# A change to a kernel

A Trainium2 kernel in Tile. Each change is traced through the code before it is run; then its result is given, and at the end why.

## The inputs

From the reference program:

~~~python
D_MODEL = 1024
BATCH = 1
SEQ = 512
DEPTH = 1
DEC_BATCH = 1
DEC_SEQ = 256
PAST_LEN = 128
N_META = 16
NORM_EPS = 1e-6
SSM_WIDTH = D_MODEL // 2
SSM_GROUP = 16
SSM_GROUPS = SSM_WIDTH // SSM_GROUP
SSM_STATE = 64
SSM_DT_MIN = 1e-3
SSM_DT_MAX = 1e-1
RET_HEADS = 4
RET_QK_DIM = 128
RET_V_DIM = 2 * RET_QK_DIM
RET_QK_WIDTH = RET_HEADS * RET_QK_DIM
RET_V_WIDTH = RET_HEADS * RET_V_DIM
RET_CHUNK = 128
ROPE_BASE = 10000.0
D_FF = ((-(-8 * D_MODEL // 3) + 255) // 256) * 256
IN_SPLITS = (SSM_WIDTH, RET_QK_WIDTH, RET_QK_WIDTH, RET_V_WIDTH, RET_V_WIDTH, D_MODEL, D_MODEL)
IN_WIDTH = sum(IN_SPLITS)
IN_SPLIT_POINTS = tuple(sum(IN_SPLITS[:i + 1]) for i in range(len(IN_SPLITS) - 1))
kernel_name = "hybrid_s5_retention_encoder"
_drawn_inputs = setup_inputs
def setup_inputs(seed: int = 0) -> dict:
    key = jax.random.key(seed)
    ks = jax.random.split(key, 24)
    f32 = jnp.float32
    def normal(k, shape):
        return jax.random.normal(k, shape, f32)
    def dense(k, fan_in, fan_out):
        return normal(k, (DEPTH, fan_in, fan_out)) * fan_in ** -0.5
    def gain(k, shape):
        return 1.0 + 0.02 * normal(k, shape)
    ssm_shape = (DEPTH, 2, SSM_GROUPS, SSM_STATE)
    b_shape = (DEPTH, 2, SSM_GROUPS, SSM_STATE, SSM_GROUP)
    c_shape = (DEPTH, 2, SSM_GROUPS, SSM_GROUP, SSM_STATE)
    n_idx = jnp.arange(SSM_STATE, dtype=f32)
    heads = jnp.arange(RET_HEADS, dtype=f32)
    decay_init = jnp.log(2.0 ** (5.0 + heads) - 1.0)
    return {
        "x_prompt": normal(ks[0], (BATCH, SEQ, D_MODEL)),
        "x_sample": normal(ks[1], (DEC_BATCH, DEC_SEQ, D_MODEL)),
        "meta_tokens": 0.5 * normal(ks[2], (N_META, D_MODEL)),
        "norm_mix_g": gain(ks[3], (DEPTH, D_MODEL)),
        "w_in": dense(ks[4], D_MODEL, IN_WIDTH),
        "ssm_lam_re": -0.5 + 0.01 * normal(ks[5], ssm_shape),
        "ssm_lam_im": jnp.pi * n_idx + 0.01 * normal(ks[6], ssm_shape),
        "ssm_log_step": jax.random.uniform(ks[7], (DEPTH, 2, SSM_GROUPS), f32,
                                           math.log(SSM_DT_MIN), math.log(SSM_DT_MAX)),
        "ssm_b_re": normal(ks[8], b_shape) * (2 * SSM_GROUP) ** -0.5,
        "ssm_b_im": normal(ks[9], b_shape) * (2 * SSM_GROUP) ** -0.5,
        "ssm_c_re": 0.5 * normal(ks[10], c_shape),
        "ssm_c_im": 0.5 * normal(ks[11], c_shape),
        "ssm_d": normal(ks[12], (DEPTH, SSM_WIDTH)),
        "w_ssm_glu": dense(ks[13], SSM_WIDTH, 2 * D_MODEL),
        "ret_decay_logit": decay_init + 0.01 * normal(ks[14], (DEPTH, 2, RET_HEADS)),
        "w_ret_out": dense(ks[15], RET_V_WIDTH, D_MODEL),
        "w_out": dense(ks[16], D_MODEL, D_MODEL),
        "norm_ffn_g": gain(ks[17], (DEPTH, D_MODEL)),
        "w_ffn_in": dense(ks[18], D_MODEL, 2 * D_FF),
        "w_ffn_out": dense(ks[19], D_FF, D_MODEL),
        "norm_final_g": gain(ks[20], (D_MODEL,)),
    }
def setup_inputs(seed=0):
    import zlib
    import numpy as np
    out = dict(_drawn_inputs(seed))
    spreads = {}
    factors = {'norm_mix_g': 3.965, 'ssm_lam_re': 8.0, 'norm_ffn_g': 4.087, 'norm_final_g': 2.958}
    for name, (base, spread) in spreads.items():
        noise = np.random.default_rng([zlib.crc32(name.encode()), seed]).standard_normal(out[name].shape)
        drawn = base * np.exp(spread * noise) if base else spread * noise
        out[name] = jnp.asarray(drawn.astype(out[name].dtype))
    for name, factor in factors.items():
        out[name] = (out[name] * factor).astype(out[name].dtype)
    return out
~~~

## The kernel

This version passes the check below. Parts that the changes do not touch are left out, as marked.

~~~python
import math
from collections import deque
import concourse.bass as bass
import concourse.tile as tile
from concourse import mybir
from concourse.masks import make_identity
F32 = mybir.dt.float32
F32R = mybir.dt.float32r
I32 = mybir.dt.int32
AF = mybir.ActivationFunctionType
ALU = mybir.AluOpType
PSUM = bass.MemoryType.PSUM
DRAM = bass.MemoryType.DRAM
D = 1024
NM = 16
SP = 512
SS = 256
NT = SP + SS
NA = NT + NM
KT = D // 128
H = 4
DV = 256
G = 32
DFF = 2816
KF = DFF // 128
EPS = 1e-6
MAGIC = 12582912.0
QSCALE = 128 ** -0.5
SPILL = 10
WR = 3
WH = 6
EARLY = (1, 2)
AH = 6
WARM = 24
NPLAIN = 20
NC = 3
# ... lines 37 to 46 stand in the diff
Y_T = (72, 3.91)
N0 = 11
def build(nc, tc, I, O):
    V = nc.vector
    A = nc.scalar
    P = nc.gpsimd
    T = nc.tensor
    def pool(name, bufs=1, side=None, space=None):
        kw = {}
        if space is not None:
            kw["space"] = space
        if side is not None:
            kw["side"] = side
        if space is not DRAM:
            kw["reuse_waits"] = "tile"
        return tc.tile_pool(name=name, bufs=bufs, **kw)
    def raw(t):
        return t.bitcast(F32)
    def mm3(out, l, r, start, stop):
        T.matmul(out, l[0], r[0], start=start, stop=False)
        T.matmul(out, l[0], r[1], start=False, stop=False)
        T.matmul(out, l[1], r[0], start=False, stop=stop)
    def mm(out, l, r, start=True, stop=True):
        T.matmul(out, l, r, start=start, stop=stop)
    def tt(e, out, a, b, op):
        e.tensor_tensor(out=out, in0=a, in1=b, op=op)
    def ts(e, out, a, s1, op0, s2=None, op1=None):
        if op1 is None:
            e.tensor_scalar(out=out, in0=a, scalar1=s1, scalar2=None, op0=op0)
        else:
            e.tensor_scalar(out=out, in0=a, scalar1=s1, scalar2=s2, op0=op0, op1=op1)
    def stt(out, a, s, b, op0, op1):
        V.scalar_tensor_tensor(out=out, in0=a, scalar=s, in1=b, op0=op0, op1=op1)
    def act(out, a, f, **kw):
        A.activation(out=out, in_=a, func=f, **kw)
    C3, C4 = P, P
    MUL, ADD, SUB = ALU.mult, ALU.add, ALU.subtract
    ctx = []
    def enter(cm):
        p = cm.__enter__()
        ctx.append(cm)
        return p
    def leave(cm):
        ctx.remove(cm)
        cm.__exit__(None, None, None)
    dr = enter(pool("dr", space=DRAM))
    uscr = dr.tile([512, 8, 99], F32, name="uscr")
    yscr = dr.tile([512, 8, 97], F32, name="yscr")
    kdscr = dr.tile([G, 16, 15, 16], F32, name="kdscr")
    fbscr = dr.tile([G // 4, 128, 2, 4, 128], F32, name="fbscr")
    kqscr = dr.tile([2 * H, 128, NA], F32, name="kqscr")
    vscr = dr.tile([H, 128, 6, DV], F32, name="vscr")
    vmscr = dr.tile([H, NM, DV], F32, name="vmscr")
    zscr = dr.tile([H, 128, 6, DV], F32, name="zscr")
    tabscr = dr.tile([H, 128, 6, 256], F32, name="tabscr")
    gascr = dr.tile([KT, 128, NT], F32, name="gascr")
    gbscr = dr.tile([KT, 128, NT], F32, name="gbscr")
    pp_cm = pool("pp", bufs=2, space=PSUM)
    pp = enter(pp_cm)
    p1_cm = pool("p1", bufs=4, space=PSUM)
    p1 = enter(p1_cm)
    def pair():
        return pp.tile([128, 2, 512], F32, name="pair", tag="pair")
    def single():
        return p1.tile([128, 512], F32, name="single", tag="single")
    cp = enter(pool("cp"))
    ident = cp.tile([128, 128], F32, name="ident")
    make_identity(nc, ident)
    mhalf = cp.tile([128, 8], F32, name="mhalf")
    P.memset(mhalf, -0.5)
    zero8 = cp.tile([128, 8], F32, name="zero8")
    P.memset(zero8, 0.0)
    wk = enter(pool("wk"))
    def load(src, p=None):
        if p is None:
            r = wk.tile([128, 1024], F32, name="wraw", tag="wraw", bufs=WR)
        else:
            r = p.tile([128, 1024], F32, name="wrax", tag="wrax")
        nc.sync.dma_start(out=r, in_=src)
        return r
# ... lines 127 to 158 left out
    gp = hp = ha = pb = None
# ... lines 160 to 168 left out
    def weights():
        for i in range(NPLAIN):
            yield from plain(i)
        for i in range(12):
            yield from units.pop(i) if i in units else pair_unit(i)
        for j in range(44, len(srcs)):
            yield from plain(j)
# ... lines 176 to 311 left out
    def s5_params():
# ... lines 313 to 317 left out
        yield from pexp(dt, G)
# ... lines 319 to 321 left out
        def magnitude():
            tt(V, mag, lr, dt, MUL)
            yield
            yield from pexp(mag, G)
        def angle():
# ... lines 327 to 330 left out
            yield from chain(
# ... lines 332 to 356 left out
            yield from together(sine(), cosine())
            for _ in range(2):
                s2, c2t = tmp(), tmp()
                yield from chain(
# ... lines 361 to 365 left out
        def denominator():
            yield from chain(
# ... lines 368 to 371 left out
        yield from together(angle(), magnitude(), denominator())
# ... lines 373 to 391 left out
        def inputs():
            t1, t2, t3, t4, cr, ci, nr = (tmp() for _ in range(7))
            ai = pw[:, 1, 1, :]
            yield from chain(
# ... lines 396 to 416 left out
        yield from together(inputs(), powers())
# ... lines 418 to 602 left out
    def e_lane():
        def transposed(e):
            et = s5.tile([128, 2, BK, 128], F32, name="et", tag="et", bufs=2)
            for ri in range(2):
                ps = single()
                for g in range(BK):
                    T.transpose(ps[:, g * 128:(g + 1) * 128],
                                e[ri][:, g, 1:9].rearrange("p t h -> p (t h)"), ident)
                act(et[:, ri].rearrange("p g c -> p (g c)"), ps, AF.Copy)
            return et
        es = {0: gbank(0, pwE, 0, Bb, False)}
        ets = {}
        yield
        es[1] = gbank(1, pwE, 0, Bb, False)
        ets[0] = transposed(es[0])
        V.memset(X[64:128, :, :, 0:2], 0.0)
        V.memset(X[64:128, :, :, 66:67], 0.0)
        yield
        for b in range(NB):
            if b + 2 < NB:
                es[b + 2] = gbank(b + 2, pwE, 0, Bb, False)
            if b + 1 < NB:
                ets[b + 1] = transposed(es.pop(b + 1))
            yield
            et = ets.pop(b)
            for g2 in range(BK // 2):
                ps = single()
                psv = ps[:, :396].rearrange("p (g r c) -> p r g c", g=2, r=2)
                for gg in range(2):
                    g = g2 * 2 + gg
                    for ri in range(2):
                        mm(psv[:, ri, gg], et[:, ri, g, :], Vt[:, b * BK + g, :])
                gs = slice(b * BK + g2 * 2, b * BK + g2 * 2 + 2)
                act(X[0:64, :, gs, :], psv[0:64], AF.Copy)
                act(X[64:128, :, gs, 2:66], psv[64:128, :, :, 65:1:-1], AF.Copy)
                V.tensor_copy(out=X[64:128, :, gs, 67:99], in_=psv[64:128, :, :, 98:66:-1])
            if b == NB - 3:
                late_params()
            yield
    def scan_lane():
        Xf = X.rearrange("p r g c -> p (r g) c")
        A8f = A8.rearrange("p k r g -> p k (r g)")
        def step(dst, src, nseq, parts):
            pr = s5.tile([128, 2, 2, 64], F32, name="prod", tag="prod", bufs=1)
            pv = pr[:parts, :nseq]
            sh = [parts, nseq, 2, 64]
            def seqs(s0):
                a = Xf[:parts, :, s0:s0 + 65 * (nseq - 1) + 1:65] if nseq > 1 else Xf[:parts, :, s0:s0 + 1]
                return a.rearrange("p x s -> p s x")
            tt(V, pv, seqs(src)[:, :, None, :].to_broadcast(sh),
               A8f[:parts, None].to_broadcast(sh), MUL)
            d = seqs(dst)
            tt(V, d, d, pv[:, :, 0, :], ADD)
            dv = (X[:parts, :, :, dst:dst + 65 * (nseq - 1) + 1:65] if nseq > 1
                  else X[:parts, :, :, dst:dst + 1])
            sw = pv[:, :, 1, :].rearrange("p s (r g) -> p s r g", r=2)[:, :, ::-1, :]
            tt(V, dv.rearrange("p r g s -> p s r g"), dv.rearrange("p r g s -> p s r g"), sw, ADD)
        step(1, 0, 1, 64)
        V.tensor_copy(out=X[0:64, :, :, 66:67], in_=X[0:64, :, :, 1:2])
        yield
        for i in range(63):
            step(2 + i, 1 + i, 2 if i < 31 else 1, 128)
            yield
    tabled = [0]
    def table_lane():
        bms = [s5t.tile([128, 2, BK, 48], F32, name=f"bm{i}") for i in range(2)]
        for bm in bms:
            P.memset(bm, 0.0)
        fs, kss = {}, {}
        for b in range(NB + 2):
            tabled[0] = b - 1
            if b < NB:
                gs = slice(b * BK, (b + 1) * BK)
                fs[b] = gbank(b, pwF, 1, Cc, True)
                bm = bms[b % 2]
                for ri in range(2):
                    act(bm[0:64, ri, :, 0:16], Bb[0:64, ri, gs], AF.Copy)
                    act(bm[64:128, ri, :, 16:32], Bb[64:128, ri, gs], AF.Copy)
                    act(bm[:, ri, :, 32:48], Bb[:, ri, gs], AF.Copy)
            if b > 1:
                gs = slice((b - 2) * BK, (b - 1) * BK)
                ks = kss.pop(b - 2)
                k0 = ks[32:48, :, 0, :]
                tt(V, k0, k0, Dg[32:48, :, gs].rearrange("p h g -> p g h"), ADD)
                kd = kdscr[gs].rearrange("g h l k -> h g l k")
                nc.sync.dma_start(out=kd[:, :, 0:7], in_=ks[16:32, :, 2:9])
                nc.sync.dma_start(out=kd[:, :, 7:8], in_=ks[32:48, :, 0:1])
                nc.sync.dma_start(out=kd[:, :, 8:15], in_=ks[0:16, :, 1:8])
            if 0 < b < NB + 1:
                f, bm = fs.pop(b - 1), bms[(b - 1) % 2]
                for ri in range(2):
                    nc.sync.dma_start(out=fbscr[b - 1, :, ri], in_=f[ri][:, :, 1:9].rearrange("p g t h -> p g (t h)"))
                ks = s5t.tile([48, BK, 9, 16], F32, name="ks", tag="ks", bufs=2)
                for g2 in range(BK // 2):
                    ps = single()
                    psv = ps[:48, :288].rearrange("p (g c) -> p g c", g=2)
                    for gg in range(2):
                        g = g2 * 2 + gg
                        for ri in range(2):
                            mm(psv[:, gg], bm[:, ri, g, :],
                               f[ri][:, g].rearrange("p t h -> p (t h)"), ri == 0, ri == 1)
                    act(ks[:, g2 * 2:g2 * 2 + 2].rearrange("p g j h -> p g (j h)"), psv, AF.Copy)
                kss[b - 1] = ks
            yield
    GK = 2 * math.sqrt(2 / math.pi)
    def y_lane():
        def tables(b):
            while tabled[0] <= b:
                next(lanes["s"])
# ... lines 712 to 734 left out
        for _ in lanes["r"]:
# ... lines 736 to 748 left out
                    mm(psv[:, g], fb[:, 0, g, :], sy[:, 0, g, :], False, False)
                    mm(psv[:, g], fb[:, 1, g, :], sy[:, 1, g, :], False, True)
                pss[b] = psv
                if b + 2 < NB:
                    fbs[b + 2] = load_f(b + 2)
                if b % 2 and b // 2 + 2 < NB // 2:
                    tgs[b // 2 + 2] = load_t(b // 2 + 2)
            if b > 0:
                c = b - 1
                psv = pss.pop(c)
                if c % 2 == 0:
                    yss[c // 2] = s5.tile([128, 2 * BK, 97], F32, name="ys", tag="ys", bufs=2)
                ys = yss[c // 2]
                t1 = s5.tile([128, BK, 97], F32, name="gt1", tag="tm", bufs=1)
                act(t1, psv, AF.Square)
                ts(V, t1, t1, 0.044715 * GK, MUL, GK, ADD)
                tt(V, t1, psv, t1, MUL)
                act(t1, t1, AF.Sigmoid)
                tt(V, ys[:, c % 2 * BK:(c % 2 + 1) * BK], psv, t1, MUL)
                if c % 2:
                    yv = yscr[64 * c - 64:64 * c + 64].rearrange("(g h) t c -> t h g c", h=16)
                    for t in range(8):
                        nc.sync.dma_start(out=yv[t], in_=ys[16 * t:16 * t + 16])
            yield
    def decay_params():
        e, nx = tmp(8), tmp(8)
        ts(V, nx, dlg, -1.0, MUL)
        yield
        tt(V, e, nx, dlg, ALU.min)
        yield
        yield from pexp(e, 8)
        z, zz, s, l = tmp(8), tmp(8), tmp(8), tmp(8)
        ts(V, z, e, 2.0, ADD)
        yield
        V.reciprocal(out=z, in_=z)
        yield
        tt(V, z, z, e, MUL)
        yield
        tt(V, zz, z, z, MUL)
        yield
        ts(V, s, zz, 1.0 / 17, MUL)
        yield
        for c in (15, 13, 11, 9, 7, 5, 3):
            stt(s, s, 1.0 / c, zz, ADD, MUL)
            yield
        ts(V, l, dlg, 0.0, ALU.min)
        yield
        stt(s, s, 1.0, z, ADD, MUL)
        yield
        stt(lgc, s, -2.0, l, MUL, ADD)
        yield
        lf, lb = lgc[:, 0:4], lgc[:, 4:8]
        for j, (src, c) in enumerate(((lf, 1.0), (lf, -1.0), (lf, 255.0), (lb, 1.0), (lb, -1.0), (lb, 256.0))):
            ts(V, dcols[:, j, :], src, c, MUL)
            yield
        act(carry, lf, AF.Exp, scale=256.0)
        act(wm, lf[:16], AF.Exp, scale=midx[:, 0:1])
    def ret_tables():
        def rt(tag):
            return s5.tile([128, 2, 256], F32, name="rt", tag=tag, bufs=2)
        for h in range(H):
            def dc(j):
                return dcols[:, j, h:h + 1]
            wq, wk_ = rt("ys"), rt("ys")
            act(wq[:, 0], jrow, AF.Exp, scale=dc(0), bias=dc(0))
            act(wq[:, 1], jrow, AF.Exp, scale=dc(4), bias=dc(5))
            yield
            act(wk_[:, 0], jrow, AF.Exp, scale=dc(1), bias=dc(2))
            act(wk_[:, 1], jrow, AF.Exp, scale=dc(3))
            nc.sync.dma_start(out=tabscr[h][:, 2:4], in_=wq)
            yield
            nc.sync.dma_start(out=tabscr[h][:, 4:6], in_=wk_)
            yield
            dm, dt_ = rt("tg"), rt("tg")
            ts(V, dm, rel, 0.0, ALU.max, dc(0), MUL)
            yield
            ts(V, dt_, rel, 0.0, ALU.min, dc(4), MUL)
            tt(V, dm, dm, dt_, ADD)
            yield
            act(dm, dm, AF.Exp)
# ... lines 829 to 837 stand in the diff
        return [x[:, KH[r], TH[c]] for x in n1]
    B11, B21, T1, T2, B22, T3, T4 = range(7)
    nops = {B11: quarter(0, 0), B21: quarter(1, 0), B22: quarter(1, 1), T1: quarter(0, 1)}
    def rsum(out, op, c, eng):
        hi, lo = (raw(x[:, c]) for x in nops[op])
        tt(eng, out, hi, lo, ADD)
    def n1_split(op, c, x, eng=V):
        hi, lo = nops[op]
        act(hi[:, c], x, AF.Copy)
        tt(eng, lo[:, c], x, raw(hi[:, c]), SUB)
    def sums_lane():
        for c in range(4):
            b11, b12, b22 = (tc_.tile([128, 384], F32, name=n, tag=n) for n in ("b11", "b12", "b22"))
            rsum(b12, T1, c, P)
            rsum(b22, B22, c, P)
            tt(P, b22, b22, b12, SUB)
            rsum(b11, B11, c, P)
            yield
            n1_split(T3, c, b22)
            tt(P, b11, b11, b22, ADD)
            hi, lo = (raw(x[:, c]) for x in nops[B21])
            tt(P, b12, hi, b11, SUB)
            tt(P, b12, b12, lo, ADD)
            yield
            n1_split(T2, c, b11)
            n1_split(T4, c, b12)
            yield
    dlg = s5.tile([128, 8], F32, name="dlg")
    midx = s5.tile([16, 1], F32, name="midx")
# ... lines 867 to 878 stand in the diff
        while events and events[0][0] <= clock[0] + 0.01:
            run_event(events.popleft()[1])
    cms = {}
    def run_event(name):
        nonlocal tn1, tc_
        if name == "free":
            for n in "es":
                for _ in lanes[n]:
                    pass
            leave(st_cm)
            leave(sp_cm)
            cms["tn"] = pool("tn1", side="right")
            tn1 = enter(cms["tn"])
            for op in (T4, T3, T2):
                nops[op] = [tn1.tile([128, 4, 384], F32R, name=f"n1t{op}{x}") for x in ("hi", "lo")]
            cms["tc"] = pool("tc", side="right")
            tc_ = enter(cms["tc"])
            lanes["c"] = sums_lane()
        else:
            next(lanes[name], None)
    tn1 = tc_ = None
    def bank():
        return pb.tile([128, 512], F32, name="bank", tag="bank")
    def small(name, bufs=1):
        return gp.tile([128, 384], F32, name=name, tag=name, bufs=bufs)
    def gate_pair(i, done):
        def prod(op):
            w = ws.next()
            ps = bank()[:, :384]
            for k in range(4):
                mm3(ps, [x[:, k * 128:(k + 1) * 128] for x in w], [x[:, k, :] for x in nops[op]], k == 0, k == 3)
            return ps
        q1, u1, u2 = small("q1"), small("u1"), small("u2")
        act(q1, prod(B11), AF.Copy)
        yield
        c11 = small("c", NC)
        tt(V, c11, prod(B21), q1, ADD)
        done(i, 0, 0, c11)
        yield
        tt(V, u1, prod(T2), q1, ADD)
        yield
        c12 = small("c", NC)
        tt(V, c12, prod(B22), u1, ADD)
        yield
        tt(V, u2, prod(T3), u1, ADD)
        yield
        c21 = small("c", NC)
        tt(V, c21, prod(T4), u2, ADD)
        done(i, 1, 0, c21)
        yield
        c22 = small("c", NC)
        p5 = prod(T1)
        tt(V, c12, p5, c12, ADD)
        done(i, 0, 1, c12)
        tt(V, c22, p5, u2, ADD)
        done(i, 1, 1, c22)
        yield
    def gate_done(i, r, c, x):
        act(x, x, AF.Sigmoid)
        nc.sync.dma_start(out=(gbscr if r else gascr)[i][:, TH[c]], in_=x)
    def gate_pairs():
        for i in range(KT):
            yield from gate_pair(i, gate_done)
    st = [dict() for _ in range(H)]
    def hilo(name, shape, src, eng=V, p=None):
        p = p or hp
        hi = p.tile(shape, F32R, name=name + "hi", tag=name + "hi")
        lo = p.tile(shape, F32R, name=name + "lo", tag=name + "lo")
        act(hi, src, AF.Copy)
        tt(eng, lo, src, raw(hi), SUB)
        return hi, lo
    def tab(h, name, j, bufs=1, p=None):
        t = (p or hp).tile([128, 2, 256], F32, name=name, tag=name, bufs=bufs)
        nc.sync.dma_start(out=t, in_=tabscr[h][:, 2 * j:2 * j + 2])
        return t
    def rotated(i, n):
        x = (hp if i % 2 else ha).tile([128, NA], F32, name="kr", tag="qr" if i % 2 else "kr", bufs=1 + i % 2)
        s = ha.tile([128, NA], F32, name="sw", tag="sw", bufs=1)
        nc.sync.dma_start(out=x[:, :n], in_=kqscr[i][:, :n])
        nc.sync.dma_start(out=s[0:64, :n], in_=kqscr[i][64:128, :n])
# ... lines 959 to 1005 left out
        return ha.tile([128, 2, DV], F32, name="vr", tag="vr", bufs=2)
# ... lines 1007 to 1094 left out
    t1s = {}
    def t1_sum(c, eng):
        x = small(("q1", "u1", "u2")[c]) if c < 3 else hp.tile([128, 512], F32, name="sr", tag="sr", bufs=1)[:, :384]
        b1 = hp.tile([128, 2, DV], F32, name="zo", tag="zo", bufs=1).rearrange("p a b -> p (a b)")[:, :384]
        rsum(x, T1, c, eng)
        rsum(b1, B11, c, eng)
        tt(eng, x, x, b1, SUB)
        t1s[c] = x
# ... lines 1103 to 1111 left out
        gp = enter(cms["gp"])
        cms["ha"] = pool("ha", side="right")
        ha = enter(cms["ha"])
# ... lines 1115 to 1152 left out
            n = 384 + meta * b
            for kh in range(2):
                for k in range(4 * kh, 4 * kh + 4):
                    mm3(ps[:, b, :n], wsl(w, k * 128, 128), [x[:, k, 384 * b:384 * b + n] for x in n1],
                        k == 0, k == KT - 1)
                if kh == 0:
                    yield HALF / 2
            act(s[:, 384 * b:384 * b + n], ps[:, b, :n], AF.Copy, scale=QSCALE if i % 2 else 1.0)
            yield HALF / 2
        nc.sync.dma_start(out=kqscr[i][:, :NT + meta], in_=s[:, :NT + meta])
    def v_unit(h):
        ws.ahead = 2
        w = []
        for g in ((0, 1), (2, 3), (4, 5, 6)):
            pr = pair()
            ps = [pr[:, 0, :DV], pr[:, 1, :DV]] + ([single()[:NM, :DV]] if len(g) > 2 else [])
            for kh in range(2):
                if len(w) < 4:
                    w += ws.two()
                for p, j in zip(ps, g):
                    for k in range(4 * kh, 4 * kh + 4):
                        mm3(p, [x[:, k, 128 * j:128 * j + rows[j]] for x in n1], wsl(w, k * 256, 256),
                            k == 0, k == KT - 1)
                    yield HALF / 3
            s = stage()
            act(s[:, :512].rearrange("p (j c) -> p j c", j=2), pr[:, :, :DV], AF.Copy)
            nc.sync.dma_start(out=vscr[h][:, g[0]:g[0] + 2], in_=s[:, :512].rearrange("p (j c) -> p j c", j=2))
            if len(g) > 2:
                s = stage()
                act(s[:NM, :DV], ps[2], AF.Copy)
                nc.sync.dma_start(out=vmscr[h], in_=s[:NM, :DV])
    def v_last(h):
        w = []
        pre = b_steps()
        for g in ((0, 1), (2, 3), (4, 5, 6)):
            ps = [bank() for _ in g]
            for kh in range(2):
                if len(w) < 4:
                    w += ws.two()
                for p, j in zip(ps, g):
                    for k in range(4 * kh, 4 * kh + 4):
                        mm3(p[:rows[j], :DV], [x[:, k, 128 * j:128 * j + rows[j]] for x in n1],
                            wsl(w, k * 256, 256), k == 0, k == KT - 1)
                    next(pre, None)
            for p, j in zip(ps, g):
                s = small("c", NC)[:rows[j], :DV]
                act(s, p[:rows[j], :DV], AF.Copy)
                nc.sync.dma_start(out=vscr[h][:, j] if j < 6 else vmscr[h], in_=s)
        for _ in pre:
            pass
    def plain_units():
        for i in range(2 * H):
            yield from kq_unit(i)
        for h in range(H - 1):
            yield from v_unit(h)
    next(lanes["e"])
    u_block(0, 1)
    u_out(0)
    uws[3] = ws.two()
    u_block(1, 1)
    u_out(1)
    u_block(2, 1)
    u_out(2)
    u_block(3, 0)
    next(lanes["e"])
    u_block(3, 1)
    fetch(6)
    u_out(3)
    nc.sync.dma_start(out=dlg, in_=I["dlg"].to_broadcast([128, 8]))
    nc.sync.dma_start(out=midx, in_=I["midx"])
    nc.sync.dma_start(out=rel, in_=I["rel"])
    nc.sync.dma_start(out=jrow, in_=I["jrow"])
    ws.ahead = WH - 2
    passed(0)
    for t in plain_units():
        passed(t)
    passed(1000)
    for g in lanes.values():
        for _ in g:
            pass
# ... lines 1233 to 1240 stand in the diff
                mm3(ps[:, b, :384], wsl(w, k * 128, 128),
                    [x[:, k, b * 384:(b + 1) * 384] for x in zT], k == 0, k == KT - 1)
    def z_load(h):
        if h < H:
            z = g2.tile([128, 6, DV], F32, name="z", tag="z", bufs=2)
            nc.sync.dma_start(out=z, in_=zscr[h])
            zs[h] = z
    zs = {}
    for h in range(H):
        slots = [
            lambda: (k_split(h), vm_split(h)),
            lambda: (z_out(h - 1, 0) if h else 0, v_split(h, 0)),
            lambda: (k_states(h), q_decay(h)),
            lambda: (v_split(h, 1), None),
            lambda: (k_load(h + 1), v_split(h, 2)),
            lambda: (scores(h, 2), None),
            lambda: (vm_load(h + 1), v_load(h + 1, 0)),
            lambda: (states(h), k_turn(h + 1)),
            lambda: (k_rope(h + 1), None),
            lambda: (outs(h, 2), scores(h, 1), q_load(h + 1)),
            lambda: (z_out(h, 2), None),
            lambda: (outs(h, 1), scores(h, 0), q_turn(h + 1)),
            lambda: (z_out(h, 1), dm_load(h + 1), q_rope(h + 1)),
            lambda: (outs(h, 0), q_split(h + 1)),
# ... lines 1265 to 1270 stand in the diff
                g2 = enter(g2_cm)
                z_load(0)
                z_load(1)
            if i not in SKIP[h]:
                f()
    z_out(H - 1, 0)
    f(100)
    leave(cms["hp"])
    zt_cm = pool("ztp")
    ztp = enter(zt_cm)
    zT = [ztp.tile([128, KT, NT], F32R, name=f"zT{s}") for s in ("hi", "lo")]
    def z_features(h, r, c, sg):
        ps = bank()[:, :384]
        for i in range(3):
            T.transpose(ps[:, i * 128:i * 128 + 128], zs[h][:, 3 * c + i, r * 128:(r + 1) * 128], ident)
        x = g2.tile([128, 384], F32, name="zx", tag="zx", bufs=2)
        tt(V, x, ps, sg, MUL)
        hi, lo = (t[:, 2 * h + r, TH[c]] for t in zT)
        act(hi, x, AF.Copy)
        tt(P, lo, x, raw(hi), SUB)
    todo = deque()
    def g_done(h, r, c, x):
        s = g2.tile([128, 384], F32, name="gs", tag="gs", bufs=2)
        act(s, x, AF.Sigmoid)
        tt(P, x, x, s, MUL)
        todo.append([0, lambda: z_features(h, r, c, x)])
    for h in range(H):
        if h:
            z_load(h + 1)
        for _ in gate_pair(h, g_done):
            for t in todo:
                t[0] += 1
            if todo and todo[0][0] > 2:
                todo.popleft()[1]()
    leave(cms["pb"])
    pp_cm = pool("pp", bufs=2, space=PSUM)
    pp = enter(pp_cm)
    p1_cm = pool("p1", bufs=4, space=PSUM)
    p1 = enter(p1_cm)
    def bank():
        return single()
    rps = []
    for m in range(2):
        w = ws.two()
        ps = pair()
        ret_out(ps, w, range(6))
        rps.append((ps, w))
        while todo:
            todo.popleft()[1]()
    man.__exit__(None, None, None)
    leave(g2_cm)
    leave(cms["gp"])
    leave(cms["tn"])
    leave(n1p_cm)
    wx_cm = pool("wx", side="right")
    wx = enter(wx_cm)
    we_cm = pool("we", side="right")
    we = enter(we_cm)
    mx_cms = [pool(n, side="right") for n in ("mxp2", "mxp1")]
    mxps = [enter(c) for c in mx_cms]
    mx2 = [mxps[0].tile([128, KT, 384], F32R, name=f"mx2{s}") for s in ("hi", "lo")]
    mx1 = [mxps[1].tile([128, KT, 384], F32R, name=f"mx1{s}") for s in ("hi", "lo")]
    gl_cm = pool("glp")
    glp = enter(gl_cm)
    yT = [glp.tile([128, 4, NT], F32R, name=f"yT{s}") for s in ("hi", "lo")]
    for m in range(4):
        yr = wx.tile([128, 8, 97], F32, name="yr", tag="nx2", bufs=2)
        nc.sync.dma_start(out=yr, in_=yscr[128 * m:128 * m + 128])
        for lo_, hi_, c0 in ((0, SP, 0), (SP, NT, 65)):
            n = (hi_ - lo_) // 8
            oh = yT[0][:, m, lo_:hi_].rearrange("p (c t) -> p t c", t=8)
            ol = yT[1][:, m, lo_:hi_].rearrange("p (c t) -> p t c", t=8)
            act(oh, yr[:, :, c0:c0 + n], AF.Copy)
            tt(V, ol, yr[:, :, c0:c0 + n], raw(oh), SUB)
    sgbs = []
    def ret_evac(m):
        ps, w = rps[m]
        sgb = glp.tile([128, 2, 384], F32, name="sgb", tag="sgb", bufs=3)
        nc.sync.dma_start(out=sgb, in_=gbscr[m].rearrange("p (b c) -> p b c", b=2))
        tt(V, sgb, ps[:, :, :384], sgb, MUL)
# ... lines 1351 to 1387 left out
    B11, B21, T1, T2, B22, T3, T4 = range(7)
# ... lines 1389 to 1439 left out
    def weights_b():
        for kp in range(4):
            yield from whole(I["wo"][0, kp])
        for kp in range(2):
            yield from whole(I["wo"][1, kp])
        for kp in range(2, 4):
            yield from whole(I["wo"][1, kp], p=we, bufs=4, tag="e")
        for m in EARLY:
            yield from ffn_early(m)
        for m in range(KF):
            yield from ffn_unit(m)
# ... lines 1451 to 1490 left out
    def rows_second(ps, j, nx, mid):
        b1 = keep[j]
        h21, l21 = (raw(x) for x in at(B21, j))
        hi = {op: at(op, j)[0] for op in (T1, T2, B22, T3, T4)}
        lo = {op: at(op, j)[1] for op in (T1, T2, B22, T3, T4)}
# ... lines 1496 to 1500 left out
        act(hi[T1], x1, AF.Copy)
# ... lines 1502 to 1506 left out
        low(V, T1, x1)
# ... lines 1508 to 1579 left out
    def small(name, bufs=1):
# ... lines 1581 to 1583 left out
        q1, c11 = small("q1", 3), small("c11", 3)
# ... lines 1585 to 1600 left out
    def gated(m, get, fr):
# ... lines 1602 to 1612 left out
        act(q5, get(T1), AF.Copy)
# ... lines 1614 to 1883 left out
def kernel(**inputs):
    import concourse.bacc as _bacc
    from concourse.bass_utils import run_bass_kernel_spmd as _run
# ... lines 1887 to 1897 left out
~~~

## The check

Each version is built for the chip and then run in the instruction-level simulator with its race detector on. The run must end, and the outputs must be finite and agree with the reference within bounds. A version can fail by a data race, a semaphore race, a deadlock, NaN or inf, wrong values, a read of memory that it has not written, or a refusal by the build. The simulator fills memory that was never written with NaN and refuses most reads of bytes that still belong to an earlier tile. Tile gives a tile its slot at its first write; tiles of one tag take their slots in the order in which the code first writes them, while other ready work may be reordered; a deadlock over slots is found when the kernel is built.

## Change 1, to the kernel above

~~~diff
--- before.py
+++ after.py
@@ -37,10 +37,12 @@
 VLP = (0, 1, 2)
 SKIP = ((), (), (), ())
 Z_SLOT = 9
+T1_AT = (1, 2, 3, 4)
 HALF = 3.84
 E_T = (0, 0.5)
 R_T = (12, 0.8)
-D_T = (10, 0.652)
+D_T = (10, 0.6)
+X_T = (38, 1.5)
 S_T = (8, 6.0)
 T_FREE = 72
 C_DT = 3.308
@@ -829,9 +831,6 @@
             yield
             nc.sync.dma_start(out=tabscr[h][:, 0:2], in_=dm)
             yield
-    def decay_lane():
-        yield from decay_params()
-        yield from ret_tables()
     KH = [slice(0, 4), slice(4, 8)]
     TH = [slice(0, 384), slice(384, 768)]
     def quarter(r, c):
@@ -867,12 +866,12 @@
     rel = s5.tile([128, 2, 256], F32, name="rel")
     jrow = s5.tile([128, 256], F32, name="jrow")
     tp.append(s5)
-    lanes = {"e": e_lane(), "r": scan_lane(), "s": table_lane(), "y": y_lane(), "d": decay_lane()}
+    lanes = {"e": e_lane(), "r": scan_lane(), "s": table_lane(), "y": y_lane(), "d": decay_params(), "x": ret_tables()}
     clock = [0.0]
     def spread(name, t0, dt, n):
         return [(t0 + dt * i, name) for i in range(n)]
     events = deque(sorted(
-        spread("e", *E_T, 16) + spread("r", *R_T, 64) + spread("s", *S_T, 10) + spread("d", *D_T, 90)
+        spread("e", *E_T, 16) + spread("r", *R_T, 64) + spread("s", *S_T, 10) + spread("d", *D_T, 45) + spread("x", *X_T, 24)
         + [(T_FREE, "free")] + spread("c", T_FREE + 0.1, C_DT, 12) + spread("y", *Y_T, 12), key=lambda e: e[0]))
     def passed(t):
         clock[0] += t
@@ -1233,8 +1232,6 @@
     b_start()
     v_last(H - 1)
     ws.ahead = 4
-    for c in range(4):
-        n1_split(T1, c, t1s[c])
     def ret_out(ps, w, ks):
         for b in range(2):
             for k in ks:
@@ -1265,6 +1262,9 @@
         ]
         for i, s in enumerate(slots):
             s()
+            if h == 0 and i in T1_AT:
+                c = T1_AT.index(i)
+                n1_split(T1, c, t1s[c])
             if h == H - 1 and i == Z_SLOT:
                 leave(cms["ha"])
                 g2_cm = pool("g2", side="right")
~~~

### Trace

1. The diff, hunk by hunk.
 - Constants: new `T1_AT = (1, 2, 3, 4)`. `D_T` becomes (10, 0.6), and `X_T = (38, 1.5)` is new.
 - `decay_lane`, which ran `decay_params` and then `ret_tables` in one generator, is removed.
 - The lanes dict has "d" as `decay_params()` and "x" as `ret_tables()`. Events become 45 for d and 24 for x, in place of 90 for d. Touched, among others: `dcols`, `tabscr`, and tags "ys" and "tg" of pool `s5`.
 - The loop `n1_split(T1, c, t1s[c])` after `v_last` is removed.
 - The four splits are added to the slot loop for h == 0 at i = 1, 2, 3, 4, after `s()` and before `f()`. Touched: `nops[T1]`, and the tiles under `t1s` (tags q1, u1, u2, sr).

2. Order of d before x. Events fire in time order. The last d event is at 10 + 44·0.6 = 36.4 and the first x event is at 38, so x starts after 45 calls of d. Could `dcols` still be unwritten then? The yields in `decay_params` are 2 before `pexp`, then k inside it, then z, reciprocal, z·e, zz, s (5), the loop (7), l, s, lgc (3), and six for `dcols`: 23 + k. The sixth column is written on call 23 + k, so k ≤ 22 is enough. The body of `pexp` is left out. The old 90 calls had to cover 23 + k + 28 or leave a remainder to the drain, which fixes no value of k. This stays open; the printed lines show no fault.

3. The number of x calls. Per head the yields of `ret_tables` are: after wq, after wk_ and the first DMA, after the second DMA, after dm, after the add, after Exp, after the last DMA. That is 7 per head and 28 in all, against 24 events. Are the last tables lost? `for g in lanes.values()` runs every generator to its end, in dict order e, r, s, y, d, x (c later). The remaining calls run there, before `dm_load` reads head 3. The missing four events close.

4. Tags shared by x and y. Calls 22, 23 and 24 fall at 69.5, 71 and 72.5; they are wq, wk_ and the second DMA of head 3. Call 25, the first with head 3's "tg" tiles, comes in the drain after y has ended. The first y event is at 72. A "ys" tile of y is made only at b = 1, on a later y event, after both rt("ys") tiles have their DMA reads issued. Tag "tg" from y's loads finishes before head 3's `dm` and `dt_` are made. Both tags have bufs=2 and the order is acyclic. Tile tracks the DMA reads, so release waits for them.

5. "free" at 72 drains e and s and leaves `st_cm` and `sp_cm`. `ret_tables` uses `s5`, `dcols`, `rel` and `jrow`; `rel` and `jrow` are printed in `s5`. The d lane's events have ended by 36.4. No printed access of x goes into a closed pool.

6. Legality of the moved split. `n1_split` is an ACT copy into `hi[:, c]` and a VectorE subtract into `lo[:, c]`, both SBUF. Operands are those of the removed loop. `nops[T1]` is `quarter(0, 1)`, a view of `n1`, so it overwrites n1 in place. The last readers of the whole n1 are `v_last`'s matmuls, coded before it. B11, B21 and B22 name other quarters.

7. First reader of the new T1. `gate_pair` does B11, B21, T2, B22, T3, T4, T1, one product per step. The printed list has 14 slots; 4 heads × 14 = 56 = 8 pairs × 7 steps, so `f()` advances one step per slot (its body is left out). T1 is then read at slot 6 of h = 0, and the last split comes at slot 4. No stale T1 value follows.

8. Lifetimes of the sources. `t1_sum` places x in `small(("q1", "u1", "u2")[c])` for c = 0, 1, 2, and `small` has bufs=1. `gate_pair` begins with `q1, u1, u2 = small("q1"), small("u1"), small("u2")`, in the same tags. Does a gate write precede a split?
 - u1: step 3, slot 2. Split c = 1 is at slot 2 before `f()`. Closed.
 - u2: step 5, slot 4. Split c = 2 is at slot 3. Closed.
 - sr: split c = 3 is at slot 4; its other users are in left-out lines.
 - q1: step 1, slot 0, `act(q1, prod(B11), AF.Copy)`. Split c = 0 is at slot 1, after it.

9. The q1 case by hand. After `b_start` and `v_last` the q1 slot holds `t1s[0]`. At h = 0, i = 0: 0 is not in `T1_AT`, no split, then `f()` issues the B11 matmuls and the ACT copy into the second q1 tile. That first write needs the only slot, which is free after the last accessor of `t1s[0]`. Those accessors are `act(hi[:, 0], t1s[0])` on ScalarE and the subtract on VectorE, both issued at i = 1. In code order ScalarE has the copy into q1 first and the split's copy second. The Trainium skill's PSUM page states that the ScalarE queue is strict FIFO, so if this order stands the first waits for the second for ever.

10. Can the split be moved ahead? It needs only `t1s[0]` and the end of v_last's reads, so it is ready work and a free scheduler could place it first. Against that, this stretch runs up to `man.__exit__(None, None, None)`, a context entered in left-out lines whose effect cannot be read here. The hand-made slots would suit one that holds the written order. In the removed version all four splits stood before the first `f()`, so the order was safe either way.

11. Weighing. The lanes change closes apart from the unseen yield count of `pexp`. The gate's use of T1 closes. The open inversion is q1: one slot, written by the gate at slot 0, while its old tile is still to be read by the split at slot 1. Tile guards the slot, so neither a race nor wrong values follow; the outcome is a slot cycle or a silent reordering. The forecast is a deadlock over q1 found at build, with a pass close behind if ready work may overtake there.

Verdict before the run: it deadlocks (chance of passing: 42 in 100).

### Result

The version deadlocked.

~~~text
DeadlockException: Deadlock detected!
Tile q1_3575 (needed by I-3607, InstActivation from kernel.py::83) is waiting for a slot of tag 'q1' (without tag= or offset=, a tile's tag is its name) of pool 'gp' (bufs=1); all of that tag's slots are held by q1_3331.
Tile vr_3612 (needed by I-3613, InstDMACopy from kernel.py::1013) is waiting for a slot of tag 'vr' (without tag= or offset=, a tile's tag is its name) of pool 'ha' (bufs=2); all of that tag's slots are held by vr_3412, vr_3573.
If the tiles on a line above must be live at the same time, raise bufs= for their tag or give some of them another tag.
  line 1894, in kernel: with tile.TileContext(nc) as tc:
~~~

## Trying a fix

Steps 8 and 9 found it: q1_3331, the tile of t1s[0], holds the one 'q1' slot in 'gp', and q1_3575, for I-3607, waits. T1_AT starts at 1. The split must precede the gate's first f(). The vr_3612 wait likely follows from the stalled ScalarE queue.

~~~diff
--- before.py
+++ after.py
@@ -38,5 +38,5 @@
 SKIP = ((), (), (), ())
 Z_SLOT = 9
-T1_AT = (1, 2, 3, 4)
+T1_AT = (0, 1, 2, 3)
 HALF = 3.84
 E_T = (0, 0.5)
~~~

Split c = 0 now stands before the first f(), so q1 is released before the gate writes it; u1 and u2 are split at slots 1 and 2, ahead of their gate writes at 2 and 4. The sr tile is read at slot 3, earlier than before. A left-out user of sr in slots 1 to 3, or too many yields in pexp for the 45 d events, remains the risk; both look less likely than a pass. Chance of passing: 84 in 100.

The patched version passed the check.

The patched version passed, though it was not run on a chip. That confirms the q1 order. It brings no fault from sr, whose other users stand in left-out lines; the pass does not tell where they are. The patch cures the fault and keeps the splits spread over four slots, each one slot earlier. No run tested the lane hunks alone.

## Why change 1 failed

A one-slot tile needs every reader of its old tile placed where it does not wait behind the new tile's first write. The rule comes from `small` with bufs=1 in the code and from the Trainium skill's PSUM page, which gives ScalarE a strict FIFO queue. That queue only keeps the order that the build gives it; the deadlock shows that the build did not place the split of `t1s[0]` ahead of the gate's write. Before the change, the loop after `v_last` put all four splits ahead of the first `f()`.

On a chip. The build stops while the instructions are being ordered, so no program exists and nothing reaches a chip.

The trace in hindsight. The forecast was right, and steps 8 and 9 decided it.

The result settles step 10's doubt: the split was not moved ahead. That `man` holds the written order remains likely. Step 7's one gate step per `f()`, step 9's holder of q1 and step 2's count for `pexp` rested on left-out lines; the message names `q1_3331` as the holder, and the pass after the split of `t1s[0]` was moved ahead bears out that it is that tile. The patched version keeps the lane split and passes, so 45 calls of d and 24 of x bring no fault that the check finds, though the count for `pexp` stays unseen.

To carry over. When a read of a one-slot tile is moved later among hand-ordered steps, list each step that first writes the next tile of that tag. Check that no moved read has to wait behind that write, either in the order of one engine or through a wait on another.
